# A change to a kernel

A Trainium2 kernel in Tile for eight cores. Each change is traced through the code before it is run; then its result is given, and at the end why.

## The inputs

From the reference program:

~~~python
D_MODEL = 1024
BATCH = 1
SEQ = 512
DEPTH = 1
GRID_W = 64
CTX_LEN = 256
HEAD_DIM = 64
ROPE_THETA = 10000.0
NORM_EPS = 1e-6
Q_BLOCK = 128
DIFF_HEADS = 4
DIFF_V_DIM = 2 * HEAD_DIM
DIFF_WIDTH = DIFF_HEADS * DIFF_V_DIM
GQA_Q_HEADS = 8
GQA_KV_HEADS = 2
GQA_GROUP = GQA_Q_HEADS // GQA_KV_HEADS
GQA_WIDTH = GQA_Q_HEADS * HEAD_DIM
MIX_WIDTH = DIFF_WIDTH + GQA_WIDTH
GQA_KV_WIDTH = GQA_KV_HEADS * HEAD_DIM
IN_COLS = 3 * DIFF_WIDTH + GQA_WIDTH + 2 * GQA_KV_WIDTH
_IN_SPLITS = (DIFF_WIDTH, 2 * DIFF_WIDTH, 3 * DIFF_WIDTH,
              3 * DIFF_WIDTH + GQA_WIDTH, 3 * DIFF_WIDTH + GQA_WIDTH + GQA_KV_WIDTH)
PEER_HEADS = 8
PEER_N_KEYS = 128
PEER_N_EXPERTS = PEER_N_KEYS * PEER_N_KEYS
PEER_QUERY_DIM = 256
PEER_HALF = PEER_QUERY_DIM // 2
PEER_TOPK = 16
PEER_CHUNK = 128
kernel_name = "hymba_diffattn_gqa_peer_dit"
_drawn_inputs = setup_float32
def setup_float32(seed: int = 0) -> dict:
    key = jax.random.key(0)
    ks = jax.random.split(key, 24)
    D = D_MODEL
    nrm = lambda k, shape, s: jax.random.normal(k, shape, jnp.float32) * s
    return {
        "x": nrm(ks[0], (BATCH, SEQ, D), 1.0),
        "c": nrm(ks[1], (BATCH, D), 1.0),
        "ctx": nrm(ks[2], (BATCH, CTX_LEN, D), 1.0),
        "c_ctx": nrm(ks[3], (D,), 1.0),
        "w_mod": nrm(ks[4], (DEPTH, D, 6 * D), 0.5 * D ** -0.5),
        "b_mod": nrm(ks[5], (DEPTH, 6 * D), 0.01),
        "norm1_g": 1.0 + nrm(ks[6], (DEPTH, D), 0.02),
        "norm2_g": 1.0 + nrm(ks[7], (DEPTH, D), 0.02),
        "w_in": nrm(ks[8], (DEPTH, D, IN_COLS), D ** -0.5),
        "w_out": nrm(ks[9], (DEPTH, MIX_WIDTH, D), MIX_WIDTH ** -0.5),
        "diff_lq1": nrm(ks[10], (DEPTH, HEAD_DIM), 0.1),
        "diff_lk1": nrm(ks[11], (DEPTH, HEAD_DIM), 0.1),
        "diff_lq2": nrm(ks[12], (DEPTH, HEAD_DIM), 0.1),
        "diff_lk2": nrm(ks[13], (DEPTH, HEAD_DIM), 0.1),
        "diff_subln_g": 1.0 + nrm(ks[14], (DEPTH, DIFF_V_DIM), 0.02),
        "gqa_q_norm_g": 1.0 + nrm(ks[15], (DEPTH, HEAD_DIM), 0.02),
        "gqa_k_norm_g": 1.0 + nrm(ks[16], (DEPTH, HEAD_DIM), 0.02),
        "peer_wq": nrm(ks[17], (DEPTH, D, PEER_HEADS * PEER_QUERY_DIM), D ** -0.5),
        "peer_subkeys": nrm(ks[18], (DEPTH, PEER_HEADS, 2, PEER_N_KEYS, PEER_HALF), PEER_HALF ** -0.5),
        "peer_u": nrm(ks[19], (DEPTH, PEER_N_EXPERTS, D), D ** -0.5),
        "peer_v": nrm(ks[20], (DEPTH, PEER_N_EXPERTS, D), (PEER_HEADS * PEER_TOPK) ** -0.5),
        "final_norm_g": 1.0 + nrm(ks[21], (D,), 0.02),
    }
def setup_float32(seed=0):
    import zlib
    import numpy as np
    out = dict(_drawn_inputs(seed))
    spreads = {}
    factors = {'b_mod': 5.908,
     'norm1_g': 8.0,
     'norm2_g': 8.0,
     'diff_lq1': 8.0,
     'diff_lq2': 4.989,
     'diff_subln_g': 8.0,
     'gqa_q_norm_g': 8.0,
     'gqa_k_norm_g': 8.0,
     'peer_wq': 3.715,
     'peer_subkeys': 3.704,
     'peer_u': 4.157,
     'peer_v': 3.704,
     'final_norm_g': 2.743}
    for name, (base, spread) in spreads.items():
        noise = np.random.default_rng([zlib.crc32(name.encode()), seed]).standard_normal(out[name].shape)
        drawn = base * np.exp(spread * noise) if base else spread * noise
        out[name] = __import__('jax').numpy.asarray(drawn.astype(out[name].dtype))
    for name, factor in factors.items():
        out[name] = (out[name] * factor).astype(out[name].dtype)
    return out
def setup_inputs():
    return {k: jnp.asarray(v).astype(jnp.bfloat16) for k, v in setup_float32(0).items()}
~~~

## The kernel

This version passes the check below. Parts that the changes do not touch are left out, as marked.

~~~python
import contextlib
import math
import ml_dtypes
import numpy as np
import concourse.bass as bass
from concourse import mybir
BF = mybir.dt.bfloat16
F16 = mybir.dt.float16
F32 = mybir.dt.float32
U32 = mybir.dt.uint32
I32 = mybir.dt.int32
AF = mybir.ActivationFunctionType
OP = mybir.AluOpType
AX = mybir.AxisListType
EPS = 1e-6
LIMIT = 171008
KEEP = ("x1T", "h2", "gfr", "qT", "wq")
def input_shard_spec():
    eight = ("core_a", "core_b", "hbm")
    return {
        "peer_wq": (None, None, eight),
        "peer_subkeys": (None, eight, None, None, None),
        "peer_u": (None, eight, None),
        "peer_v": (None, eight, None),
    }
# ... lines 26 to 42 left out
def kernel(tc, ins, outs):
    nc = tc.nc
    V, S, P, T, SY = nc.vector, nc.scalar, nc.gpsimd, nc.tensor, nc.sync
# ... lines 46 to 52 left out
    iota = np.tile(np.arange(128, dtype=np.float32), (128, 1))
    iota16 = np.tile(np.repeat(np.arange(16, dtype=np.float32), 16), (128, 1))
# ... lines 55 to 59 left out
    with contextlib.ExitStack() as st:
        cp = st.enter_context(tc.sbuf_pool(name="cp", bufs=1))
        fx = st.enter_context(tc.sbuf_pool(name="fx", bufs=1))
        wk = st.enter_context(tc.sbuf_pool(name="wk", bufs=2))
        ps = st.enter_context(tc.psum_pool(name="ps", bufs=1))
        def bank(shape, dt, name, tag="b"):
            return ps.tile(shape, dt, name=name, tag=tag, bufs=2)
        def bank2(name):
            return ps.tile([128, 1024], F32, name=name, tag="s2", bufs=2)
        held, freed = [], []
        def big(shape, dt, name):
            size = -(-int(np.prod(shape[1:])) * mybir.dt.size(dt) // 32) * 32
            if size <= 600 or name in KEEP:
                return fx.tile(shape, dt, name=name)
            spots = {0, LIMIT - size} | {b for _, b, _ in held} | {a - size for a, _, _ in held if a >= size}
            spots |= {e for pair in freed for e in pair}
            best = None
            for lo in spots:
                hi = lo + size
                if hi > LIMIT or any(a < hi and lo < b for a, b, _ in held):
                    continue
                age = max([n + 1 for n, (a, b) in enumerate(freed) if a < hi and lo < b], default=0)
                key = (age, lo if size > 2100 else -lo, lo)
                if best is None or key < best:
                    best = key
            assert best is not None, (name, size, sorted(held))
            lo = best[2]
            held.append((lo, lo + size, name))
            return cp.tile(shape, dt, name=name, offset=lo)
        def done(*names):
            for n in names:
                for h in [x for x in held if x[2] == n]:
                    held.remove(h)
                    freed.append(h[:2])
# ... lines 94 to 100 left out
        yr = [big([128, 1024], BF, f"yr{q}") for q in range(4)]
        shared = [mod1[:], mod2[:], oR[:], hT[0][:], hT[1][:]] + [t[:] for t in cr + Gr + pr + yr]
        cc = st.enter_context(tc.collective(replica_groups=[list(range(8))], shared_outs=shared, sems=27))
        sem = list(cc.sems)
        def send(dst, src, i, **kw):
            inc = cc.remote_dma_broadcast_einops(dst, src, remote_sem=sem[i], **kw)
            cc.wait_inc(sem[i], inc, acquire=[dst])
# ... lines 108 to 112 left out
        S.dma_start(out=rows[0:8, :], in_=ins["c"][0].rearrange("(k p) -> k p", p=128))
        S.dma_start(out=rows[8:16, :], in_=ins["c_ctx"][:].rearrange("(k p) -> k p", p=128))
        bcst_t = big([128, 1536], BF, "bcst_t")
        S.dma_start(out=bcst_t[:, 0:128], in_=bcst_d[:, 0:128])
        wm1 = big([128, 8, 256], BF, "wm1")
        SY.dma_start(out=wm1[:], in_=ins["w_mod"][0].rearrange("(k p) n -> p k n", p=128)[:, :, bass.ds(pid * 256, 256)])
        xn = [big([128, 2, 1024], BF, f"xn{i}") for i in range(3)]
        P.dma_start(out=rows[16:64, :], in_=ins["b_mod"][0].rearrange("(k p) -> k p", p=128))
        P.dma_start(out=rows[64:72, :], in_=ins["norm1_g"][0].rearrange("(k p) -> k p", p=128))
        SY.dma_start(out=xn[0][:], in_=ins["ctx"][0].rearrange("(q p) d -> p q d", p=128))
        x_src = ins["x"][0].rearrange("(q p) d -> p q d", p=128)
        SY.dma_start(out=xn[1][:, 0, :], in_=x_src[:, 0, :])
        idb = bcst_t[:, 0:128]
# ... lines 126 to 131 left out
        QL = big([128, 4, 2, 128], F16, "QL")
        P.memset(QL[:], 0.0)
        def rsqrt_mean(dst, src, n):
            S.activation(dst, src, AF.Ln, scale=1.0 / n, bias=epst[: dst.shape[0], :])
            S.activation(dst, dst, AF.Exp, scale=-0.5)
# ... lines 137 to 145 left out
        CV = big([128, 8, 2, 2], F16, "CV")
# ... lines 147 to 150 left out
        for j in range(2):
            for k in range(8):
                T.matmul(mps[:, j, :, :], lhsT=wm1[:, k, j * 128 : (j + 1) * 128], rhs=CV[:, k, :, :], start=(k == 0), stop=(k == 7))
        def keep_warm(n, rhs, lhsT):
            warm = bank([128, 512], F32, "warm", tag="s2")
            for _ in range(n):
                T.matmul(warm[:], lhsT=lhsT, rhs=rhs, start=True, stop=True)
# ... lines 158 to 162 left out
        wi = big([128, 8, 448], BF, "wi")
        w_in = ins["w_in"][0].rearrange("(k p) n -> p k n", p=128)
        V.tensor_copy(wi[:, 0, 0:1], mine1[:, 0:1])
        rope = big([128, 2, 2, 4, 64], F32, "rope")
        rope_src = rope_d[:, :].rearrange("p (g a q d) -> p g a q d", g=2, a=2, q=4)
        gqk = big([128, 2, 64], BF, "gqk")
        for lo, n, off in ((0, 64, pid * 64 + 512), (64, 64, (pid // 4) * 64 + 2048), (128, 64, pid * 64), (192, 64, pid * 64 + 1536),
                           (256, 128, (pid // 2) * 128 + 1024), (384, 64, (pid // 4) * 64 + 2176)):
            SY.dma_start(out=wi[:, :, lo : lo + n], in_=w_in[:, :, bass.ds(off, n)])
            if lo == 192:
                SY.dma_start(out=rope[:, 1], in_=rope_src[:, 1])
                SY.dma_start(out=gqk[:, 0, :], in_=ins["gqa_q_norm_g"][0].partition_broadcast(128))
                SY.dma_start(out=gqk[:, 1, :], in_=ins["gqa_k_norm_g"][0].partition_broadcast(128))
            if lo == 64:
                SY.dma_start(out=xn[1][:, 1, :], in_=x_src[:, 1, :])
                SY.dma_start(out=xn[2][:], in_=x_src[:, 2:4, :])
        idh = big([128, 128], F16, "idh")
        V.tensor_copy(idh[:], idb)
        SY.dma_start(out=rope[:, 0], in_=rope_src[:, 0])
        wm2 = big([128, 8, 512], BF, "wm2")
        for i in range(2):
            SY.dma_start(out=wm2[:, 4 * i : 4 * i + 4, :],
                         in_=ins["w_mod"][0].rearrange("(k p) n -> p k n", p=128)[:, 4 * i : 4 * i + 4, bass.ds(pid * 512 + 2048, 512)])
        SY.dma_start(out=rows[72:80, :], in_=ins["norm2_g"][0].rearrange("(k p) -> k p", p=128))
        SY.dma_start(out=rows[80:81, :], in_=ins["diff_subln_g"][:, :])
        lamv = big([128, 4, 64], BF, "lamv")
        for i, n in enumerate(("diff_lq1", "diff_lk1", "diff_lq2", "diff_lk2")):
            SY.dma_start(out=lamv[:, i, :], in_=ins[n][0].partition_broadcast(128))
        xo = big([64, 1024], BF, "xo")
        xrr = ins["x"][0].rearrange("(q r t) d -> q r t d", q=4, r=8)
        for q in range(4):
            SY.dma_start(out=xo[q * 16 : (q + 1) * 16, :], in_=xrr[q, bass.ds(pid, 1), :, :].rearrange("r t d -> (r t) d"))
        skn = big([128, 2, 128], BF, "skn")
        SY.dma_start(out=skn[:], in_=ins["peer_subkeys"][0, 0].rearrange("a n d -> n a d"))
        gfw = big([128, 128], BF, "gfw")
        for g in range(8):
            SY.dma_start(out=gfw[g * 16 : (g + 1) * 16, :], in_=ins["final_norm_g"][g * 128 : (g + 1) * 128].partition_broadcast(16))
        wo = big([128, 8, 1024], BF, "wo")
        for i in range(4):
            SY.dma_start(out=wo[:, 2 * i : 2 * i + 2, :], in_=ins["w_out"][0].rearrange("(k p) n -> p k n", p=128)[:, 2 * i : 2 * i + 2, :])
        wq = big([128, 8, 256], BF, "wq")
        SY.dma_start(out=wq[:], in_=ins["peer_wq"][0].rearrange("(k p) n -> p k n", p=128))
        cst_t = big([128, 256], F32, "cst_t")
        SY.dma_start(out=cst_t[:], in_=cst_d[:, :])
        SY.dma_start(out=bcst_t[:, 128:1536], in_=bcst_d[:, 128:1536])
        idf = cst_t[:, 0:128]
        blk8 = cst_t[:, 128:256]
        xT = big([128, 8, 768], BF, "xT")
        ss = big([128, 6], F32, "ss")
        rs = big([128, 6], F32, "rs")
        def sq(q):
            junk = wk.tile([128, 1024], BF, name="junk", bufs=1)
            S.activation(junk[:], xn[q // 2][:, q % 2, :], AF.Square, accum_out=ss[:, q : q + 1])
        def xtrans(q):
            xp = bank([128, 8, 128], BF, "xp", tag="u")
            for k in range(8):
                T.transpose(xp[:, k, :], xn[q // 2][:, q % 2, k * 128 : (k + 1) * 128], idb)
            return xp
        def xcopy(q, xp, copy):
            copy(xT[:, :, q * 128 : (q + 1) * 128], xp[:])
        def gram(dst, q):
            for k in range(8):
                xq = xT[:, k, q * 128 : (q + 1) * 128]
                T.matmul(dst, lhsT=xq, rhs=xq, start=(k == 0), stop=(k == 7))
        def diag(q, src):
            junkd = wk.tile([128, 128], BF, name="junkd", bufs=1)
            V.scalar_tensor_tensor(junkd[:], src, 1.0, idb, op0=OP.mult, op1=OP.mult, accum_out=ss[:, q : q + 1])
        def ln_mean(dst, src):
            S.activation(dst, src, AF.Ln, scale=1.0 / 1024, bias=epst[:])
        xcopy(0, xtrans(0), V.tensor_copy)
        sq(0)
        sq(1)
        xcopy(1, xtrans(1), S.copy)
        rp2 = bank([128, 72], BF, "rp2")
        T.transpose(rp2[:], rows[0:72, :], idb[0:72, 0:72])
        V.tensor_copy(cols[:, 16:72], rp2[:, 16:72])
        bm = cols[:, 16:64]
# ... lines 240 to 242 left out
        A = big([128, 8, 2], F32, "A")
        AH = big([128, 8, 2], F32, "AH")
        AL = big([128, 8, 2], F32, "AL")
        B = big([128, 8, 2], F32, "B")
        SH = big([128, 8, 2, 2], F16, "SH")
# ... lines 248 to 251 left out
        V.tensor_copy(SH[:, :, :, 0], B[:])
        V.tensor_scalar_mul(AL[:], A[:], 2097153.0)
        V.tensor_sub(SH[:, :, :, 1], B[:], SH[:, :, :, 0])
        V.tensor_sub(AH[:], AL[:], A[:])
        V.tensor_sub(AH[:], AL[:], AH[:])
        V.tensor_sub(AL[:], A[:], AH[:])
        FH = [big([128, 8, 128], F16, f"FH{i}") for i in range(3)]
        FL = [big([128, 8, 128], F16, f"FL{i}") for i in range(3)]
        FV = [big([128, 8, 192], F16, f"FV{i}") for i in range(2)]
        def fold_hi(i, c0, w, ks):
            for k in ks:
                V.tensor_scalar_mul(FH[i][:, k, :], wi[:, k, c0 : c0 + 128], AH[:, k, w : w + 1])
        def fold_act(i, c0, w, ks):
            for k in ks:
                S.activation(FL[i][:, k, :], wi[:, k, c0 : c0 + 128], AF.Copy, scale=AL[:, k, w : w + 1])
        def fold(i, c0, w):
            fold_hi(i, c0, w, range(8))
            for k in range(0, 8, 2):
                V.tensor_scalar_mul(FL[i][:, k, :], wi[:, k, c0 : c0 + 128], AL[:, k, w : w + 1])
            fold_act(i, c0, w, range(1, 8, 2))
        shp = bank([128, 4, 2, 2], F32, "shp")
        shs = big([128, 4, 2], F32, "shs")
# ... lines 274 to 276 left out
        COL = (0, 128, 256, 320)
        def shift(b0, b1):
            for b in range(b0, b1):
                for k in range(8):
                    T.matmul(shp[:, b, :, :], lhsT=wi[:, k, COL[b] : COL[b] + 128], rhs=SH[:, k, :, :], start=(k == 0), stop=(k == 7))
        def shift_evac(b0, b1):
            V.tensor_reduce(shs[:, b0:b1, :], shp[:, b0:b1, :, :], axis=AX.X, op=OP.add)
            V.tensor_copy(shx[:, 0, b0:b1, :], shs[:, b0:b1, :])
            V.tensor_sub(shx[:, 1, b0:b1, :], shs[:, b0:b1, :], shx[:, 0, b0:b1, :])
        def spread(dst, parts):
            for w, b, o in parts:
                i0 = 64 if b == 3 else 0
                for a in range(2):
                    T.matmul(dst[:, o : o + 128 - i0], lhsT=shx[:, a, b, w : w + 1].to_broadcast([128, 128]), rhs=idh[:, i0:128], start=(a == 0), stop=(a == 1))
        fold(1, 0, 1)
        xcopy(2, xp2, S.copy)
        del xp2
        keep_warm(2, xn[0][:, 0, 0:512], idb)
        shift(0, 1)
        xp3 = xtrans(3)
# ... lines 297 to 299 left out
        CT = big([128, 2, 4, 2, 64], F32, "CT")
        ST = big([128, 2, 4, 2, 64], F32, "ST")
# ... lines 302 to 308 left out
        for g in (1, 0):
# ... lines 310 to 312 left out
            P.tensor_mul(ST[:, g, :, 1, :], rope[:, g, 1, :, :], gkf[:, 1, g : g + 1, :].to_broadcast([128, 4, 64]))
        def fold_v(w, k0, k1):
            P.tensor_mul(FV[w][:, k0:k1, :], wi[:, k0:k1, 256:448], A[:, k0:k1, w].unsqueeze(2).to_broadcast([128, k1 - k0, 192]))
        done("xn0", "xn1", "xn2", "rope")
        Y = big([128, 2, 4, 2, 64], F32, "Y")
        Yc = big([128, 2, 2, 64], F32, "Yc")
        VV = big([128, 6, 192], F16, "VV")
        ssg = big([128, 10], F32, "ssg")
        rsg = big([128, 10], F32, "rsg")
        Z = big([128, 2, 4, 2, 64], F32, "Z")
        t2 = big([128, 2, 4, 2, 64], F32, "t2")
        sqc = big([128, 2, 64], F32, "sqc")
        QH = big([128, 4, 2, 2, 64], F16, "QH")
        KN = big([128, 6, 2, 2, 64], F16, "KN")
        KT = [big([128, 768], F16, f"KT{hd}") for hd in range(2)]
        QHT = [big([128, 2, 512], F16, f"QT{hd}") for hd in range(2)]
        PK, PQ, PV = [None] * 2, [None] * 2, [None] * 3
        def project(dst, q, parts):
            for n_, W_ in enumerate(parts):
                for k in range(8):
                    T.matmul(dst, lhsT=xT[:, k, q * 128 : (q + 1) * 128], rhs=W_[:, k, :],
                             start=(n_ == 0 and k == 0), stop=(n_ == len(parts) - 1 and k == 7))
        fh = lambda t: t.rearrange("p h d -> p (h d)")
        def split_k(sl, Zk, E=V):
            S.copy(KN[:, sl, :, 0, :], Zk)
            E.tensor_sub(KN[:, sl, :, 1, :], Zk, KN[:, sl, :, 0, :])
        def trans_k(lo, n, copy):
            kp = bank([128, 2, n * 128], F16, "kp", tag="u")
            for hd in range(2):
                for j in range(n):
                    T.transpose(kp[:, hd, j * 128 : (j + 1) * 128], KN[:, lo + j, hd, :, :].rearrange("p a d -> p (a d)"), idh[:])
            for hd in range(2):
                (copy or (S.copy if hd else V.tensor_copy))(KT[hd][:, lo * 128 : (lo + n) * 128], kp[:, hd, :])
        def split_q_hi(sl):
            zf = Z[:, 0, sl, :, :].rearrange("p q h d -> p (q h) d")
            qh = QH[:, sl, :, :, :].rearrange("p q h a d -> p (q h) a d")
            for a in range(2):
                S.copy(qh[:, :, a, :], zf)
        def split_q_lo(sl):
            V.tensor_sub(QL[:, sl, :, 0:64], Z[:, 0, sl, :, :], QH[:, sl, :, 0, :])
        def trans_q(a):
            qps = bank([128, 2, 2, 256], F16, "qp", tag="u" if a else "b")
            for hd in range(2):
                qp = qps[:, hd, :, :]
                for j in range(2):
                    T.transpose(qp[:, 0, j * 128 : (j + 1) * 128], QH[:, 2 * a + j, hd, :, :].rearrange("p a d -> p (a d)"), idh[:])
                    T.transpose(qp[:, 1, j * 128 : (j + 1) * 128], QL[:, 2 * a + j, hd, :], idh[:])
            return qps
        def evac_q(a, qps):
            for hd in range(2):
                (S.copy if hd else V.tensor_copy)(QHT[hd][:, :, a * 256 : (a + 1) * 256], qps[:, hd, :, :])
        def rope_views(g, j):
            sl = slice(2 * j, 2 * j + 2)
            f = lambda t: t[:, g, sl, :, :].rearrange("p q h d -> p (q h d)")
            hv = lambda t: f(t).rearrange("p (a h i) -> p a h i", h=2, i=16)
            return sl, f, hv
        sqxs = {}
        def rope_t2(g, j):
            sl, f, hv = rope_views(g, j)
            sqx = sqxs[g, j] = wk.tile([128, 2, 64], F32, name="sqx", bufs=2)
            S.activation(sqx[:], Y[:, g, sl, 1, :], AF.Square)
            V.tensor_mul(hv(t2)[:, :, 0, :], hv(Y)[:, :, 1, :], hv(ST)[:, :, 0, :])
            V.tensor_mul(hv(t2)[:, :, 1, :], hv(Y)[:, :, 0, :], hv(ST)[:, :, 1, :])
        def rope_red(g, j, o):
            V.tensor_reduce(ssg[:, o : o + 2], sqxs[g, j][:], axis=AX.X, op=OP.add)
        def rope_swap(g, j, o):
            rope_t2(g, j)
            rope_red(g, j, o)
        def rope_mul(g, j, E=V):
            sl, f, hv = rope_views(g, j)
            E.tensor_mul(f(Z), f(Y), f(CT))
        def rope_add(g, j, E=V):
            sl, f, hv = rope_views(g, j)
            E.tensor_add(f(Z), f(Z), f(t2))
        def rope_sum(g, j):
            rope_mul(g, j)
            rope_add(g, j)
        def rope_norm(g, j, o, E=V):
            Zg = Z[:, g, 2 * j : 2 * j + 2, 1, :]
            E.tensor_mul(Zg, Zg, rsg[:, o : o + 2].unsqueeze(2).to_broadcast([128, 2, 64]))
        def rs_norm(o, n):
            rsqrt_mean(rsg[:, o : o + n], ssg[:, o : o + n], 64)
        def evac(g, j):
            src, off = (PK[j], shb_k[:, 0, :]) if g else (PQ[j], shb_v[:, 0:128])
            (PK if g else PQ)[j] = None
            for i in range(2):
                q = 2 * j + i
                V.scalar_tensor_tensor(fh(Y[:, g, q, :, :]), src[:, i * 128 : (i + 1) * 128], rs[:, 2 + q : 3 + q], off, op0=OP.mult, op1=OP.add)
        def project_v(t):
            if PV[t // 2] is None:
                PV[t // 2] = bank([128, 384], F32, "pv")
            project(PV[t // 2][:, (t % 2) * 192 : (t % 2 + 1) * 192], t, (FV[1 if t < 2 else 0],))
        def evac_v(t):
            o = 320 if t < 2 else 128
            V.scalar_tensor_tensor(VV[:, t, :], PV[t // 2][:, (t % 2) * 192 : (t % 2 + 1) * 192], rs[:, t : t + 1],
                                   shb_v[:, o : o + 192], op0=OP.mult, op1=OP.add)
            if t % 2:
                PV[t // 2] = None
        def mod2_part(mps2, j):
            for k in range(8):
                T.matmul(mps2[:, j, :], lhsT=wm2[:, k, j * 128 : (j + 1) * 128], rhs=CV[:, k, :, 0], start=(k == 0), stop=(k == 7))
        shift_evac(0, 1)
        PKc = bank([128, 768], F32, "pkc", tag="s2")
        for q in range(2):
            project(PKc[:, q * 128 : (q + 1) * 128], q, (FH[1], FL[1]))
        PK[0] = bank([128, 256], F32, "pk0", tag="s2")
        sq(4)
        for q in (2, 3):
            gram(PKc[:, q * 128 + 256 : q * 128 + 384], q)
        for q in (2, 3):
            diag(q, PKc[:, q * 128 + 256 : q * 128 + 384])
        project(PK[0][:, 0:128], 2, (FH[0], FL[0]))
        sk = bank([128, 256], F32, "sk")
        spread(sk, ((0, 0, 0), (1, 0, 128)))
        rsqrt_mean(rs[:, 0:4], ss[:, 0:4], 1024)
        S.copy(shb_k[:].rearrange("p w n -> p (w n)"), sk[:])
        xp4 = xtrans(4)
        project(PK[0][:, 128:256], 3, (FH[0], FL[0]))
        xp5 = xtrans(5)
        xcopy(4, xp4, S.copy)
        for q in range(2):
            V.scalar_tensor_tensor(fh(Yc[:, q, :, :]), PKc[:, q * 128 : (q + 1) * 128], rs[:, q : q + 1], shb_k[:, 1, :], op0=OP.mult, op1=OP.add)
        evac(1, 0)
        del PKc
        S.activation(sqc[:], Yc[:, :, 1, :], AF.Square)
        xcopy(5, xp5, V.tensor_copy)
        del xp4, xp5
        shift(1, 4)
        rope_t2(1, 0)
        shift_evac(1, 4)
        rope_red(1, 0, 4)
        V.tensor_reduce(ssg[:, 6:8], sqc[:], axis=AX.X, op=OP.add)
        sq(5)
        fold_hi(2, 128, 0, range(0, 8))
        rs_norm(4, 4)
        rsqrt_mean(rs[:, 4:6], ss[:, 4:6], 1024)
        fold_act(2, 128, 0, range(0, 5))
        for k in range(5, 8):
            P.tensor_scalar_mul(FL[2][:, k, :], wi[:, k, 128:256], AL[:, k, 0:1])
        PK[1] = bank([128, 256], F32, "pk1", tag="u")
        for q in (2, 3):
            project(PK[1][:, (q - 2) * 128 : (q - 1) * 128], 2 + q, (FH[0], FL[0]))
        sv = bank([128, 512], F32, "sv")
        spread(sv, ((0, 1, 0), (0, 2, 128), (0, 3, 256), (1, 2, 320), (1, 3, 448)))
        evac(1, 1)
        rope_mul(1, 0, P)
        rope_add(1, 0, P)
        rope_norm(1, 0, 4, P)
        P.tensor_mul(Yc[:, :, 1, :], Yc[:, :, 1, :], rsg[:, 6:8].unsqueeze(2).to_broadcast([128, 2, 64]))
        P.tensor_mul(Yc[:, :, 1, :], Yc[:, :, 1, :], gkf[:, 0, 1:2, :].to_broadcast([128, 2, 64]))
        rope_t2(1, 1)
        split_k(slice(2, 4), Z[:, 1, 0:2, :, :], P)
        rope_mul(1, 1)
        rope_add(1, 1)
        rope_red(1, 1, 8)
        S.copy(shb_v[:], sv[:])
        rs_norm(8, 2)
        split_k(slice(0, 2), Yc[:], P)
        del sv, sk
        for k in range(0, 8, 2):
            fold_v(0, k, k + 2)
        PQ[0] = bank([128, 256], F32, "pq0", tag="u")
        for q in range(2):
            project(PQ[0][:, q * 128 : (q + 1) * 128], 2 + q, (FH[2], FL[2]))
        PQ[1] = bank([128, 256], F32, "pq1", tag="s2")
        for q in range(2):
            project(PQ[1][:, q * 128 : (q + 1) * 128], 4 + q, (FH[2], FL[2]))
        evac(0, 0)
        rope_norm(1, 1, 8)
        rope_t2(0, 0)
        rope_red(0, 0, 0)
        rope_mul(0, 0)
        rope_add(0, 0)
        S.copy(KN[:, 4:6, :, 0, :], Z[:, 1, 2:4, :, :])
        rs_norm(0, 2)
        rope_norm(0, 0, 0)
        split_q_hi(slice(0, 2))
        V.tensor_sub(KN[:, 4:6, :, 1, :], Z[:, 1, 2:4, :, :], KN[:, 4:6, :, 0, :])
        split_q_lo(slice(0, 2))
        trans_k(0, 4, None)
        keep_warm(2, xT[:, 0, 0:512], idb)
        trans_k(4, 2, V.tensor_copy)
        for k in range(0, 8, 2):
            fold_v(1, k, k + 2)
        qps = trans_q(0)
        evac_q(0, qps)
        del qps
        evac(0, 1)
        lam_init = 0.8 - 0.6 * math.exp(0.0)
        pre = bank([128, 896], BF, "pre")
        T.transpose(pre[:, 0:81], rows[0:81, :], idb[0:81, 0:81])
        xop = pre[:, 96:608].rearrange("p (k t) -> p k t", k=8)
        for k in range(8):
            T.transpose(xop[:, k, :], xo[:, k * 128 : (k + 1) * 128], idb[0:64, 0:64])
        for a in range(2):
            T.transpose(pre[:, 608 + a * 128 : 736 + a * 128], skn[:, a, :], idb)
        rope_t2(0, 1)
        rope_red(0, 1, 2)
        rs_norm(2, 2)
        rope_mul(0, 1)
        V.tensor_copy(cols[:, 72:81], pre[:, 72:81])
        n2 = cols[:, 72:80]
        subg = big([128, 1], F32, "subg")
        V.tensor_scalar_mul(subg[:], cols[:, 80:81], 1.0 - lam_init)
        xoT = big([128, 8, 64], BF, "xoT")
        S.copy(xoT[:].rearrange("p k t -> p (k t)"), pre[:, 96:608])
        skT = big([128, 2, 128], BF, "skT")
        S.copy(skT[:].rearrange("p a n -> p (a n)"), pre[:, 608:864])
        del pre, xop
        done("FH0", "FH1", "FH2", "FL0", "FL1", "FL2")
# ... lines 523 to 527 left out
        def score(u):
            hd, q = u % 2, u // 2
            sp = sps[u] = bank2("sp")
            for a in range(2):
                lq = QHT[hd][:, a, q * 128 : (q + 1) * 128]
                T.matmul(sp[:, 0:512], lhsT=lq, rhs=KT[hd][:, 0:512], start=(a == 0), stop=(a == 1))
                T.matmul(sp[:, 512:768], lhsT=lq, rhs=KT[hd][:, 512:768], start=(a == 0), stop=(a == 1))
        def soft(u):
            sp = sps.pop(u)
            nm = wk.tile([128, 1], F32, name="nm", bufs=4)
            V.tensor_reduce(nm[:], sp[:, 0:768], axis=AX.X, op=OP.max, negate=True)
            sm = wk.tile([128, 1], F32, name="sm", bufs=6)
            S.activation(pts[u % 4][:], sp[:, 0:768], AF.Exp, bias=nm[:], accum_out=sm[:])
            st_[u] = sm
        def ptrans(u):
            pp = pps[u] = bank([128, 768], F16, "pp", tag="u")
            for kt in range(6):
                T.transpose(pp[:, kt * 128 : (kt + 1) * 128], pts[u % 4][:, kt * 128 : (kt + 1) * 128], idh[:])
        def pcopy(u):
            (S.copy if u == 2 else V.tensor_copy)(pTs[u % 3][:], pps.pop(u)[:])
            V.reciprocal(st_[u][:], st_[u][:])
        def values(u):
            hd, q = u % 2, u // 2
            c0, c1 = (0, 128) if hd == 0 else (128, 192)
            op_ = bank([128, 128], F32, "op_")
            for kt in range(6):
                T.matmul(op_[:, 0 : c1 - c0], lhsT=pTs[u % 3][:, kt * 128 : (kt + 1) * 128], rhs=VV[:, kt, c0:c1], start=(kt == 0), stop=(kt == 5))
            S.activation(osb[:, q, c0:c1], op_[:, 0 : c1 - c0], AF.Copy, scale=st_[u][:])
        lpr = big([128, 2, 64], F32, "lpr")
        ls = big([128, 2], F32, "ls")
# ... lines 558 to 560 left out
        def lam(step):
# ... lines 562 to 569 left out
            elif step == 3:
                idw = idb.rearrange("p (r s t) -> p r s t", r=4, s=2)
                V.scalar_tensor_tensor(pick32[:].rearrange("p (r t) -> p r t", r=4), idw[:, :, 1, :], nlam[:], idw[:, :, 0, :], op0=OP.mult, op1=OP.add)
            elif step == 4:
# ... lines 574 to 584 left out
        rope_norm(0, 1, 2)
        split_q_hi(slice(2, 4))
        evac_v(4)
        evac_v(5)
        split_q_lo(slice(2, 4))
        score(2)
        ptrans(0)
# ... lines 592 to 603 left out
        for t in range(4):
            evac_v(t)
        done("xT", "wi", "FV0", "FV1")
        u_src = ins["peer_u"][0].rearrange("(i p) d -> p i d", p=128)
        uT, uns = {}, []
        def u_load(c, after=None):
            uns.append(big([128, 2, 1024], BF, f"un{c}"))
            if after is not None:
                P.tensor_copy(uns[c][:, 0, 0:1], after)
            SY.dma_start(out=uns[c][:], in_=u_src[:, c * 2 : c * 2 + 2, :])
        ups = {}
        def u_mm(i):
            up = ups[i] = bank([128, 8, 128], BF, "up", tag="u")[:]
            for k in range(8):
                T.transpose(up[:, k, :], uns[i // 2][:, i % 2, k * 128 : (k + 1) * 128], idb)
        pairs = {}
        def u_half(i):
            j = i % 2
            pair = pairs.pop(i) if j else bank([128, 2, 8, 128], BF, "up2", tag="s2")
            if not j:
                pairs[i + 1] = pair
            ups[i] = pair[:, j, :, :]
            for k in range(8):
                T.transpose(pair[:, j, k, :], uns[i // 2][:, j, k * 128 : (k + 1) * 128], idb)
        def u_pair(i):
            u_half(i)
            u_half(i + 1)
        def u_copy(i, eng):
            if i // 2 not in uT:
                uT[i // 2] = big([128, 8, 256], BF, f"uT{i // 2}")
            eng(uT[i // 2][:, :, (i % 2) * 128 : (i % 2 + 1) * 128], ups.pop(i))
            if i % 2 == 1:
                done(f"un{i // 2}")
# ... lines 637 to 661 left out
        del mps2
        u_half(2)
        u_copy(2, V.tensor_copy)
        values(6)
        values(7)
        send(oR[:], osb[:].rearrange("p q d -> p (q d)"), 2, rearrange="R (S p) f -> S (R p) f")
        done("KN", "QH", "QL", "KT0", "KT1", "QT0", "QT1", "VV", "pt0", "pt1", "pt2", "pt3", "pT0", "pT1", "pT2")
        done("CT", "ST", "Y", "Yc", "Z", "t2", "sqc", "gkf", "shb_k", "shb_v", "wm2")
        for c in range(4, 8):
            u_load(c, osb[:, 0, 0:1])
        u_mm(0)
        u_copy(0, V.tensor_copy)
        u_half(3)
        u_copy(3, S.copy)
        u_mm(1)
        u_copy(1, V.tensor_copy)
        u_mm(4)
        oRv = oR[:].rearrange("p (q d) -> p q d", q=4)
# ... lines 680 to 690 left out
        OT = big([128, 2, 4, 4, 16], F16, "OT")
# ... lines 692 to 698 left out
        iox = big([128, 128, 16], BF, "iox")
        P.tensor_copy(iox[:], bcst_t[:, 1408:1536].unsqueeze(2).to_broadcast([128, 128, 16]))
        ebase = big([128, 16], F32, "ebase")
        P.memset(ebase[:], math.e)
        xps_ = [bank([128, 4, 64], F32, "xps_") for _ in range(2)]
        def out_proj(part):
            for dt in range(8):
                for h in range(4):
                    T.matmul(xps_[dt // 4][:, dt % 4, :], lhsT=wo[:, part * 4 + h, dt * 128 : (dt + 1) * 128], rhs=OT[:, part, :, h, :],
                             start=(part == 1 and dt % 4 == 0 and h == 0), stop=(part == 0 and dt % 4 == 3 and h == 3))
        out_proj(1)
        u_half(6)
        u_copy(5, V.tensor_copy)
        rsd = big([128, 256], F32, "rsd")
        rsqrt_mean(rsd[:], dsp, 128)
        u_copy(4, S.copy)
        V.scalar_tensor_tensor(OT[:, 0, :, :, :].rearrange("p q h t -> p (q h t)"), odf, subg[:],
                               rsd[:], op0=OP.mult, op1=OP.mult)
        out_proj(0)
        del dp, odf, dsp, dps
        m2 = big([128, 32], F32, "m2")
        V.tensor_add(m2[:], mod2[:].rearrange("p r f -> p (r f)"), bm[:, 16:48])
        g1, B2, g2 = m2[:, 0:8], m2[:, 8:16], m2[:, 24:32]
        reps = big([128, 8, 16], F32, "reps")
        P.tensor_copy(reps[:], g2.unsqueeze(2).to_broadcast([128, 8, 16]))
        A2 = big([128, 8], F32, "A2")
        V.scalar_tensor_tensor(A2[:], m2[:, 16:24], 1.0, n2, op0=OP.add, op1=OP.mult)
        x1T = big([128, 8, 64], F32, "x1T")
        sq1 = big([128, 8, 64], BF, "sq1")
        xa = big([128, 8, 64], F32, "xa")
        xst = big([128, 4, 8, 16], F32, "xst")
        halves = [slice(0, 4), slice(4, 8)]
        for i, hs in enumerate(halves):
            V.tensor_mul(x1T[:, hs, :], xps_[i][:], g1[:, hs].unsqueeze(2).to_broadcast([128, 4, 64]))
            V.tensor_add(x1T[:, hs, :], x1T[:, hs, :], xoT[:, hs, :])
            S.activation(sq1[:, hs, :], x1T[:, hs, :], AF.Square)
        del xps_
        u_half(7)
        u_half(8)
        P.tensor_copy(xst[:], x1T[:].rearrange("p g (q t) -> p q g t", q=4))
        V.tensor_mul(xa[:], x1T[:], A2[:].unsqueeze(2).to_broadcast([128, 8, 64]))
        s1p = bank([128, 64], F32, "s1p")
        for k in range(8):
            T.matmul(s1p[:], lhsT=ones[:], rhs=sq1[:, k, :], start=(k == 0), stop=(k == 7))
        u_half(9)
        rs2 = big([128, 64], F32, "rs2")
        rsqrt_mean(rs2[:], s1p[:], 1024)
        h2 = big([128, 8, 64], F16, "h2")
        for i, hs in enumerate(halves):
            V.tensor_mul(xa[:, hs, :], xa[:, hs, :], rs2[:].unsqueeze(1).to_broadcast([128, 4, 64]))
            V.tensor_add(h2[:, hs, :], xa[:, hs, :], B2[:, hs].unsqueeze(2).to_broadcast([128, 4, 64]))
            send(hT[i][:], h2[:, hs, :].rearrange("p k t -> p (k t)"), (3, 24)[i], repeat="R p f -> S p R f")
        done("wo", "osb", "xoT", "OT", "sqd", "rsd", "sq1", "xa", "xo")
        act = big([128, 4, 16, 128], BF, "act")
        xpg = bank([128, 4, 128], F32, "xpg")
        for q in range(4):
            T.transpose(xpg[:, q, :], xst[:, q, :, :].rearrange("p g t -> p (g t)"), idf)
        gfp = bank([128, 128], F32, "gfp")
        T.transpose(gfp[:], reps[:].rearrange("p g t -> p (g t)"), idf)
        u_mm(10)
        u_mm(11)
        u_copy(6, S.copy)
        u_copy(7, S.copy)
        x1g = big([128, 4, 128], F32, "x1g")
        S.copy(x1g[:], xpg[:])
        u_copy(8, V.tensor_copy)
        u_pair(12)
        gfr = big([128, 128], F32, "gfr")
        S.copy(gfr[:], gfp[:])
        u_copy(9, V.tensor_copy)
        u_copy(10, S.copy)
        u_copy(11, V.tensor_copy)
        def hk(k):
            return hT[k // 4][:, :, k % 4 * 64 : (k % 4 + 1) * 64]
        qT = big([128, 2, 4, 8, 16], F16, "qT")
        qps_ = [bank([128, 8, 4, 16], F32, "qp_") for _ in range(2)]
        def queries(half):
            for a in range(2):
                for k in range(4 * half, 4 * half + 4):
                    T.matmul(qps_[a][:], lhsT=wq[:, k, a * 128 : (a + 1) * 128], rhs=hk(k), start=(k == 0), stop=(k == 7))
        queries(0)
        u_pair(14)
        for i in range(12, 16, 2):
            u_copy(i, S.copy)
            u_copy(i + 1, V.tensor_copy)
        queries(1)
        for a in range(2):
            qp_ = qps_[a]
            (S.copy if a else V.tensor_copy)(qT[:, a, :, :, :].rearrange("p q r t -> p r q t"), qp_[:])
        del qp_, qps_
        scs, tops, parts = {}, {}, {}
        def route_scores(q):
            sc = bank([128, 2, 128], F32, "sc")
            for a in range(2):
                T.matmul(sc[:, a, :], lhsT=qT[:, a, q, :, :].rearrange("p r t -> p (r t)"), rhs=skT[:, a, :], start=True, stop=True)
            scs[q] = sc
        def route_top(q):
            sc = scs[q]
            v16 = wk.tile([128, 2, 16], F32, name="v16")
            ix = wk.tile([128, 2, 16], U32, name="ix")
            w1 = wk.tile([128, 2, 128], F32, name="w1", bufs=1)
# ... lines 800 to 811 left out
        def route_pairs(q):
            v16, ix = tops[q]
            ixf = wk.tile([128, 2, 16], BF, name="ixf")
            V.tensor_copy(ixf[:], ix[:])
            cand = wk.tile([128, 16, 16], F32, name="cand")
# ... lines 817 to 819 left out
            best = wk.tile([128, 16], F32, name="best")
            pos = wk.tile([128, 16], U32, name="pos")
            w2 = wk.tile([128, 256], F32, name="w2")
# ... lines 823 to 827 left out
            ex = wk.tile([128, 16], F32, name="ex")
            zs = wk.tile([128, 1], F32, name="zs")
            V.tensor_scalar(ex[:], best[:], best[:, 0:1], None, op0=OP.subtract)
            P.tensor_tensor(ex[:], ebase[:], ex[:], op=OP.pow)
            ab = wk.tile([128, 2, 16], U32, name="ab")
            V.tensor_scalar(ab[:, 0, :], pos[:], 4, None, op0=OP.logical_shift_right)
            V.tensor_scalar(ab[:, 1, :], pos[:], 15, None, op0=OP.bitwise_and)
            abf = wk.tile([128, 2, 16], BF, name="abf")
            V.tensor_copy(abf[:], ab[:])
            ct = wk.tile([128, 3, 16], BF, name="ct")
            eq = wk.tile([128, 2, 16, 16], BF, name="eq")
# ... lines 839 to 844 left out
        def route_gate(q):
            ct, ex, zs = parts[q]
            V.tensor_reduce(zs[:], ex[:], axis=AX.X, op=OP.add)
            V.reciprocal(zs[:], zs[:])
            V.tensor_scalar_mul(ct[:, 2, :], ex[:], zs[:])
        def route_send(q):
            ct = parts[q][0]
            tp = bank([16, 3, 128], BF, "tp")
            for a in range(3):
                T.transpose(tp[:, a, :], ct[:, a, :], idb)
            cto = wk.tile([16, 3, 128], BF, name="cto", bufs=4)
            V.tensor_copy(cto[:], tp[:])
            send(cr[q][:], cto[:], 4 + q, rearrange="R k c (S t) -> S (R k) c t")
        hot = {}
        def one_hot(q):
            At = big([128, 128, 16], BF, f"At{q}")
            Bt = big([128, 128, 16], BF, f"Bt{q}")
            bc = lambda c: cr[q][:, c, :].unsqueeze(1).to_broadcast([128, 128, 16])
            V.tensor_tensor(Bt[:], iox[:], bc(1), op=OP.is_equal)
            V.tensor_tensor(At[:], iox[:], bc(0), op=OP.is_equal)
            hot[q] = At, Bt, big([128, 8, 16, 16], BF, f"Gs{q}")
        def one_hot_gate(q):
            At = hot[q][0]
            V.tensor_tensor(At[:], At[:], cr[q][:, 2, :].unsqueeze(1).to_broadcast([128, 128, 16]), op=OP.mult)
        def gates(q, part, n):
            At, Bt, Gs = hot[q]
            for g in range(part * n, part * n + n, n):
                gps = bank2("gps")[:].rearrange("p (t f) -> p t f", t=8) if n == 8 else bank([128, 4, 128], F32, "gps4", tag="u")[:]
                for t in range(n):
                    T.matmul(gps[:, t, :], lhsT=Bt[:, :, g + t], rhs=At[:, :, g + t], start=True, stop=True)
                S.copy(Gs[:, :, :, g : g + n].rearrange("p s i t -> p t (s i)"), gps)
            if part == 16 // n - 1:
                send(Gr[q][:], Gs[:].rearrange("p s i t -> p s (i t)"), 8 + q, rearrange="R p S f -> S p R f")
                done(f"At{q}", f"Bt{q}", f"Gs{q}")
# ... lines 879 to 881 left out
        def expert_mm(i, k0, k1):
            ap_ = aps[i] = aps.get(i) or bank([128, 8, 4, 16], F32, "ap_", tag="u")
            for k in range(k0, k1):
                T.matmul(ap_[:], lhsT=uT[i // 2][:, k, (i % 2) * 128 : (i % 2 + 1) * 128], rhs=hk(k), start=(k == 0), stop=(k == 7))
        def expert_act(i):
            S.activation(act[:, :, i, :].rearrange("p q (r t) -> p r q t", t=16), aps.pop(i)[:], AF.Gelu)
            if i % 2 == 0:
                t = big([128, 2, 1024], BF, f"vt{i // 2}")
                S.copy(t[:, 0, 0:1], act[:, 0, i, 0:1])
                SY.dma_start(out=t[:], in_=v_src[:, i : i + 2, :])
                vt.append(t)
            else:
                done(f"uT{i // 2}")
        Ws = {}
        def weigh(q, lo, hi):
            if lo == 0:
                Ws[q] = big([128, 16, 128], BF, f"W{q}")
            V.tensor_mul(Ws[q][:, lo:hi, :].rearrange("p i (r t) -> p i r t", t=16),
                         act[:, q, lo:hi, :].rearrange("p i (r t) -> p i r t", t=16),
                         Gr[q][:].rearrange("p r (i t) -> p i r t", t=16)[:, lo:hi])
# ... lines 902 to 944 left out
        g2d = tc.dram_tile([8, 128], F32, name="g2d")
        SY.dma_start(out=g2d[:, :], in_=gfr[0:128:16, :])
        g2row = big([128, 1024], F32, "g2row")
        SY.dma_start(out=g2row[:], in_=g2d[:, :].rearrange("g f -> (g f)").partition_broadcast(128))
        ysum = {}
        add = big([128, 4, 128], F32, "add")
        def finish_sum(q):
            ys = wk.tile([128, 1], F32, name="ys")
            ysq = wk.tile([128, 128], F32, name="ysq")
            if q < 3:
                y = wk.tile([128, 128], F32, name="y")
                V.tensor_add(add[:], pr[q][:, 0:4, :], pr[q][:, 4:8, :])
                V.tensor_add(add[:, 0:2, :], add[:, 0:2, :], add[:, 2:4, :])
                V.tensor_add(y[:], add[:, 0, :], add[:, 1, :])
                V.tensor_mul(y[:], y[:], gfr[:])
                V.tensor_add(y[:], y[:], x1g[:, q, :])
                V.scalar_tensor_tensor(ysq[:], y[:], 1.0, y[:], op0=OP.mult, op1=OP.mult, accum_out=ys[:])
                ysum[q] = y, ys
            else:
                rp_ = bank([128, 128], F32, "rp_")
                T.matmul(rp_[:], lhsT=idf, rhs=x1g[:, q, :], start=True, stop=False)
                for g in range(8):
                    T.matmul(rp_[:], lhsT=rselb[:, g, :], rhs=pr[q][:, g, :], start=False, stop=(g == 7))
                S.activation(ysq[:], rp_[:], AF.Square, accum_out=ys[:])
                yg = wk.tile([128, 128], F32, name="y")
                V.tensor_mul(yg[:], rp_[:], gfw[:])
                ysum[q] = yg, ys
        def finish_norm(q):
            y, ys = ysum[q]
            yp = bank([128, 1], F32, "yp")
            T.matmul(yp[:], lhsT=blk8, rhs=ys[:], start=True, stop=True)
            yr_s = wk.tile([128, 1], F32, name="yr_s")
            rsqrt_mean(yr_s[:], yp[:], 1024)
            yo = wk.tile([128, 128], BF, name="yo")
            if q < 3:
                V.scalar_tensor_tensor(yo[:], y[:], yr_s[:], gfw[:], op0=OP.mult, op1=OP.mult)
            else:
                S.mul(yo[:], y[:], yr_s[:])
            if q < 3:
                send(yr[q][:], yo[:], 20 + q, repeat="R (g p) f -> S (R p) (g f)", sizes={"g": 8})
                SY.dma_start(out=out[0, q * 128 : (q + 1) * 128, :], in_=yr[q][:])
            else:
                for i, e in enumerate((SY, S)):
                    part = yr[q][:, 512 * i : 512 * i + 512]
                    send(part, yo[64 * i : 64 * i + 64, :], 23 + 3 * i, repeat="R (g p) f -> S (R p) (g f)", sizes={"g": 4})
                    e.dma_start(out=out[0, q * 128 : (q + 1) * 128, 512 * i : 512 * i + 512], in_=part)
        def out_mm(q, i, c, w, dst):
            T.matmul(dst, lhsT=Ws[q][:, i, :], rhs=vt[i // 2][:, i % 2, c : c + w], start=(i == 0), stop=(i == 15))
        def out_send(c, w, src, k):
            pb = wk.tile([128, 512], BF, name="pb", bufs=4)
            V.tensor_mul(pb[:, 0:w], src, g2row[:, c : c + w])
            send(pr[3][:, c // 128 : (c + w) // 128, :].rearrange("p g f -> p (g f)"), pb[:, 0:w], k, rearrange="R (S p) f -> S (R p) f")
        for n in range(7):
            q, h = n // 2, n % 2
            vp = bank([128, 512], F32, "vp", tag="s2")
            for i in range(16):
                step = 16 * n + i
                if step == 8:
                    weigh(1, 0, 16)
                    route_pairs(3)
                    route_gate(3)
                if step == 42:
                    route_send(3)
                if step in (44, 86):
                    weigh(2 + step // 86, 0, 16)
                if step == 44:
                    one_hot(3)
                    one_hot_gate(3)
                if step in (46, 78, 104):
                    finish_sum(step // 30 - 1)
                if step in (20, 24, 28, 32):
                    gates(2, (step - 20) // 4, 4)
                if step in (64, 68, 72, 76):
                    gates(3, (step - 64) // 4, 4)
                if step in (72, 92):
                    finish_norm(step // 30 - 2)
                out_mm(q, i, h * 512, 512, vp[:])
            if q < 3:
                pb = wk.tile([128, 512], BF, name="pb", bufs=4)
                S.copy(pb[:], vp[:])
                send(pr[q][64 * h : 64 * h + 64, :, :], pb[:], 12 + n, rearrange="R (S t) (g f) -> S (g t) R f", sizes={"g": 4})
            else:
                out_send(0, 512, vp[:], 18)
        for c, w, k in ((512, 384, 19), (896, 128, 25)):
            vp = bank([128, 512], F32, "vp", tag="s2")
            for i in range(16):
                if c == 512 and i == 3:
                    finish_norm(2)
                out_mm(3, i, c, w, vp[:, 0:w])
            out_send(c, w, vp[:, 0:w], k)
        finish_sum(3)
        finish_norm(3)
        ms.__exit__(None, None, None)
~~~

## The check

Each version is built for the chip and then run in the instruction-level simulator with its race detector on. The run must end, and the outputs must be finite and agree with the reference within bounds. A version can fail by a data race, a semaphore race, a deadlock, NaN or inf, wrong values, a read of memory that it has not written, or a refusal by the build. The simulator fills memory that was never written with NaN and refuses most reads of bytes that still belong to an earlier tile. Tile gives a tile its slot at its first write; tiles of one tag take their slots in the order in which the code first writes them, while other ready work may be reordered; a deadlock over slots is found when the kernel is built.

## Change 1, to the kernel above

~~~diff
--- before.py
+++ after.py
@@ -714,6 +714,7 @@
         u_copy(4, S.copy)
         V.scalar_tensor_tensor(OT[:, 0, :, :, :].rearrange("p q h t -> p (q h t)"), odf, subg[:],
                                rsd[:], op0=OP.mult, op1=OP.mult)
+        u_copy(6, S.copy)
         out_proj(0)
         del dp, odf, dsp, dps
         m2 = big([128, 32], F32, "m2")
@@ -740,7 +741,9 @@
         s1p = bank([128, 64], F32, "s1p")
         for k in range(8):
             T.matmul(s1p[:], lhsT=ones[:], rhs=sq1[:, k, :], start=(k == 0), stop=(k == 7))
-        u_half(9)
+            if k == 3:
+                u_half(9)
+        u_copy(7, V.tensor_copy)
         rs2 = big([128, 64], F32, "rs2")
         rsqrt_mean(rs2[:], s1p[:], 1024)
         h2 = big([128, 8, 64], F16, "h2")
@@ -757,16 +760,15 @@
         T.transpose(gfp[:], reps[:].rearrange("p g t -> p (g t)"), idf)
         u_mm(10)
         u_mm(11)
-        u_copy(6, S.copy)
-        u_copy(7, S.copy)
+        u_copy(8, S.copy)
+        u_copy(9, S.copy)
+        u_pair(12)
         x1g = big([128, 4, 128], F32, "x1g")
         S.copy(x1g[:], xpg[:])
-        u_copy(8, V.tensor_copy)
-        u_pair(12)
+        u_pair(14)
         gfr = big([128, 128], F32, "gfr")
         S.copy(gfr[:], gfp[:])
-        u_copy(9, V.tensor_copy)
-        u_copy(10, S.copy)
+        u_copy(10, V.tensor_copy)
         u_copy(11, V.tensor_copy)
         def hk(k):
             return hT[k // 4][:, :, k % 4 * 64 : (k % 4 + 1) * 64]
@@ -777,7 +779,6 @@
                 for k in range(4 * half, 4 * half + 4):
                     T.matmul(qps_[a][:], lhsT=wq[:, k, a * 128 : (a + 1) * 128], rhs=hk(k), start=(k == 0), stop=(k == 7))
         queries(0)
-        u_pair(14)
         for i in range(12, 16, 2):
             u_copy(i, S.copy)
             u_copy(i + 1, V.tensor_copy)
@@ -982,7 +983,8 @@
                 S.mul(yo[:], y[:], yr_s[:])
             if q < 3:
                 send(yr[q][:], yo[:], 20 + q, repeat="R (g p) f -> S (R p) (g f)", sizes={"g": 8})
-                SY.dma_start(out=out[0, q * 128 : (q + 1) * 128, :], in_=yr[q][:])
+                if q < 2:
+                    SY.dma_start(out=out[0, q * 128 : (q + 1) * 128, :], in_=yr[q][:])
             else:
                 for i, e in enumerate((SY, S)):
                     part = yr[q][:, 512 * i : 512 * i + 512]
@@ -994,6 +996,7 @@
             pb = wk.tile([128, 512], BF, name="pb", bufs=4)
             V.tensor_mul(pb[:, 0:w], src, g2row[:, c : c + w])
             send(pr[3][:, c // 128 : (c + w) // 128, :].rearrange("p g f -> p (g f)"), pb[:, 0:w], k, rearrange="R (S p) f -> S (R p) f")
+            return pb
         for n in range(7):
             q, h = n // 2, n % 2
             vp = bank([128, 512], F32, "vp", tag="s2")
@@ -1031,7 +1034,9 @@
                 if c == 512 and i == 3:
                     finish_norm(2)
                 out_mm(3, i, c, w, vp[:, 0:w])
-            out_send(c, w, vp[:, 0:w], k)
+            pb = out_send(c, w, vp[:, 0:w], k)
+        S.copy(yr[3][0:1, 0:1], pb[0:1, 0:1])
+        S.dma_start(out=out[0, 256:384, :], in_=yr[2][:])
         finish_sum(3)
         finish_norm(3)
         ms.__exit__(None, None, None)
~~~

### Trace

1. The hunks in order.
   - H1: `u_copy(6, S.copy)` before `out_proj(0)`. It reads half 0 of PSUM pair (6,7), tag "s2", and makes `uT3`.
   - H2: `u_half(9)` inside the `s1p` loop after k=3, then `u_copy(7, V.tensor_copy)`. Tag "b" is left open; half 1 of pair (8,9) is written and `un3` is freed early.
   - H3: copies 8 and 9 on S, with `u_pair(12)` and `u_pair(14)` around `x1g` and `gfr`; copy 10 moves to V. Tags "s2" and "u".
   - H4: `u_pair(14)` is removed after `queries(0)`.
   - H5: the store of `yr[2]` leaves `finish_norm(2)`.
   - H6: `out_send` returns `pb`.
   - H7: `S.copy(yr[3][0:1, 0:1], pb[0:1, 0:1])`, then the `yr[2]` store on S, both before `finish_sum(3)`.

2. H1: is `ups[6]` set, and is there space? `u_half(6)` comes before `rsd` and sets `ups[6]` and `pairs[7]`, so the name exists. Each half holds 8*128*2 = 2048 bytes, one bank, so S reads one bank while `u_half(7)` later writes the next. `uT3` takes 8*256*2 = 4096 bytes before `wo` is given back. The large live tiles then are roughly `wo` 16384, `un3` to `un7` 20480, `uT0` to `uT2` 12288, `Gr` 16384, `pr` and `yr` 16384, `hT` 8192, and some 20 KiB of others: far below 171008. Space closes with wide room.

3. H1, neighbours on S: could copy 6 stall behind a transpose that needs later S work? `u_half(6)` precedes it in the code, and its slot request is where it was. Copy 6 follows the read of `odf` by V and the read of `dsp` by `rsqrt_mean`. The next S work, Square of `x1T`, needs `out_proj(0)`, which needs `OT[:, 0]` from V and not S after copy 6. No cycle appears.

4. H2: does `u_half(9)` spoil the open sum in `s1p`? `s1p` is a tag "b" tile; the transposes write half 1 of the (8,9) pair in tag "s2". The Trainium skill on PSUM says a first matmul clears bits only in its own 2 KiB bank and quadrants. The banks differ, so the sums of k=0 to 3 remain when k=4 to 7 add. `pairs.pop(9)` finds the entry that `u_half(8)` made just before. Copy 7 follows `u_half(7)`, finds `ups[7]`, and fills columns 128 to 255 of `uT3`; `done("un3")` then follows both transposes of `un3`. This place holds.

5. H3 and H4: the two "s2" slots. Pair (6,7) is live from `u_half(6)`, pair (8,9) from `u_half(8)`. `u_pair(12)` needs the (6,7) slot, whose last reader is copy 7, earlier in the code. `u_pair(14)` needs the (8,9) slot; copies 8 and 9 precede it. Then copies 12 to 15 follow. No more than two pairs are live.

6. H3, tags "u" and "b". `u_mm(10)` and `u_mm(11)` take the two "u" slots; their copies on V precede `queries(0)`, and no "u" tile is requested between. `xpg` and `gfp` take the "b" slots; their readers are `S.copy(x1g[:], xpg[:])` and `S.copy(gfr[:], gfp[:])`, both before `queries(0)` writes its two "b" tiles. On S the order is copies 8, 9, `x1g`, `gfr`, and each waits only on transposes emitted before it. Copies 8, 9, 10 and 11 each occur once, so `ups.pop` never misses. `uT4` and `uT5` still get both halves before `expert_mm`.

7. H5: does the removal lose an output? For q=2 the guard `if q < 2` skips the store; H7 stores `out[0, 256:384, :]` once from `yr[2]`. `finish_norm(2)` runs at i=3 of the c=512 loop, so its `send` and `wait_inc(..., acquire=[dst])` stand before the moved store. Rows 256 to 383 are disjoint from the last store at 384 to 511. ScalarE may issue a plain DMA. Nothing is missing there.

8. H6 and H7, the source. The last `out_send` has c=896, w=128, k=25. `V.tensor_mul(pb[:, 0:w], ...)` writes element [0,0] before `S.copy` reads it; the copy is bf16 SBUF to bf16 SBUF, legal. There are four `pb` slots and no later `pb` is requested, so the reference kept in `pb` blocks nothing.

9. H7, the destination: who else writes `yr[3][0:1, 0:1]`? `yr` is in `shared`, so peers write it. In `finish_norm(3)` the send with i=0 goes to columns 0 to 511 with `repeat="R (g p) f -> S (R p) (g f)"`: 64 source rows are 4 groups of 16, and sender R fills rows 16R to 16R+15. So sender 0 writes row 0, column 0, on every core. The local `S.copy` on cores 1 to 7 writes the same two bytes.

10. Is core 0's write ordered after core 3's `S.copy`, for example? On core 3, Tile makes core 3's own send, which names the same dst, follow `S.copy`; that send fills rows 48 to 63, not row 0. Core 0 sends after its `finish_sum(3)`, which needs `pr[3]` from every core, including core 3's send on `sem[25]`. That send reads core 3's `pb` after `V.tensor_mul`; `S.copy` also reads `pb` after the same multiply. They are two siblings of one producer: the send does not wait for `S.copy`, which is emitted later. Thus core 0's write descends from the multiply on core 3 but not from its copy.

11. Does another signal close it? `wait_inc(sem[23], inc, acquire=[dst])` on core 3 comes after `S.copy` locally, but it waits for the arriving write; it does not hold core 0 back. The moved store, `finish_sum(3)` and the Square on core 3 send nothing that core 0 needs before its own yr[3] send. Any readiness given when `tc.collective(...)` was opened lies far before `S.copy`. Printed lines show no per-send readiness; whether the builder adds one inside `remote_dma_broadcast_einops` is not visible. The Trainium skill states that engines are unsynchronized unless a semaphore joins them, so S being early in practice is timing only.

12. Was `yr[3]` safe before? Its only printed writers were sends, and each sender owned its own 16 rows, so no pair overlapped. The new copy is the first local compute write into a shared output, and it lies in another sender's row on seven cores.

13. Weighing: the transpose moves should hold in slots, banks, names and space, and the moved store keeps its data. The fault to expect is the pair of writes to `yr[3][0, 0]`, local ScalarE against core 0's remote DMA, with no printed order between them. Arrival is usually much later than the copy, so values would probably come out right; the race detector is what should object. The remaining doubt is a hidden ready handshake per send.

Verdict before the run: it fails with a data race (chance of passing: 30 in 100).

### Result

The version failed with a data race.

~~~text
concourse.bass_interp.WorkerRaceCondition: Worker process crashed during simulation: 2 (exit code 1), 3 (exit code 1), 4 (exit code 1), 5 (exit code 1), 6 (exit code 1), 7 (exit code 1), 8 (exit code 1)
Worker 2 raised bass_rust.RaceCondition: Multi-core race on yr3_126: prior op issued by core 1, current op issued by core 0 (detected on core 1)
WRITE(yr3_126) without proper synchronization with prior op WRITE(yr3_126) which is core 1 Activation instruction #139, but this WRITE is only synchronized with core 1 Activation instructions through #138.
Prior Instruction I-2262 : ACT TensorCopy wait:S[DVE_88]>=316 out=[dt.bfloat16@yr3_126_set:[[1024, 1], [1, 1]]] in=[dt.bfloat16@pb_2258_set:[[512, 1], [1, 1]]]  update:S[Activation_88]++1 layer=timed_kernel
Current Instruction I-2286 :  PL RemoteDMABroadcastHostgenTriggerAnt wait:S[Activation_88]>=140 out=[dt.bfloat16@yr3_126_set:[[1024, 128], [1, 512]]] in=[dt.bfloat16@yo_2284_set:[[128, 64], [1, 128]]] contiguous_bytes=256 remote_sem=124 remote_sem_name=collective_23_88 local_sem_update=SyncUpdate(sync_type='semaphore', id=150, ant_name='DMAHOSTGEN2_88', update_mode='sem-add-imm', update_value=16, update_reg=None) src_stride_d=0 src_stride_i=4194304 src_stride_j=262144 dst_stride_s=4194304 dst_stride_i=256 dst_stride_j=262144 dim_i=4 dim_j=16 dst_shared=False cce=0 cce_dtype=0 replica_group_siz [cut]
Prior Instruction Traceback:
File "kernel.py", line 1038, in kernel
S.copy(yr[3][0:1, 0:1], pb[0:1, 0:1])
Current Instruction Traceback:
File "kernel.py", line 1041, in kernel
finish_norm(3)
File "kernel.py", line 991, in finish_norm
send(part, yo[64 * i : 64 * i + 64, :], 23 + 3 * i, repeat="R (g p) f -> S (R p) (g f)", sizes={"g": 4})
~~~

## Trying a fix

Steps 9 and 10 found it: core 0's send I-2286 on `collective_23` knows core 1's Activation work only through #138, while `S.copy` into `yr3_126`, I-2262, is #139. The copy needs a destination that no peer writes; `junkd`, local and never read, supplies one without space.

~~~diff
--- before.py
+++ after.py
@@ -1036,5 +1036,6 @@
                 out_mm(3, i, c, w, vp[:, 0:w])
             pb = out_send(c, w, vp[:, 0:w], k)
-        S.copy(yr[3][0:1, 0:1], pb[0:1, 0:1])
+        hold = wk.tile([128, 128], BF, name="junkd", bufs=1)
+        S.copy(hold[0:1, 0:1], pb[0:1, 0:1])
         S.dma_start(out=out[0, 256:384, :], in_=yr[2][:])
         finish_sum(3)
~~~

No local compute instruction in the printed code then writes `yr[3]`, so senders again own disjoint rows. The copy still reads the last `pb` and stands before the store of `yr[2]` on ScalarE. The `junkd` slot has the same shape, and its last printed use is in `diag`, long before. The risks are a ScalarE order that changes with the scheduler and a second fault hidden by the first; both look small. Chance of passing: 91 in 100.

The patched version passed the check.

The patched version passed, which confirms that the local write to `yr[3]` was the fault; it was not run on a chip. The patch cures it: the copy stays on ScalarE, in the code just before the store of `yr[2]`. It gives up only the direct dependency on the copy of this core's own send into columns 0 to 511 of `yr[3]`; both last sends still read `yo`, which `S.mul` writes on ScalarE and which the code places after the copy. The transpose moves and the moved store passed together, and none was tested alone.

## Why change 1 failed

The rule is that a remote write and every local read or write of the same bytes on the receiver must be ordered, one after the other; the message reports two writes for which this was missing. In the first kernel the printed writers of `yr[3]` were only sends, 16 rows per sender.

On a chip the copy would land long before core 0's rows, which need several later steps, and those rows overwrite the stray element, so likely only the checker objects.

The trace in hindsight. The forecast was right, and steps 9 and 10 decided it. The patched version bears them out: with the copy sent to `junkd`, the rest of the change passed.

One statement is false, though its conclusion stands: step 11 says of `wait_inc(sem[23], inc, acquire=[dst])` that "it waits for the arriving write". The call, as made here, only declares that the semaphore will gain a count and holds no engine; this core's later reads and writes of `dst` wait for the count. The `S.copy` stands earlier in the code, so the count does not order it against the arrival, and the call does not hold core 0 back either.

Step 11's doubt, a hidden readiness per send, is settled: none ordered this pair. Step 2's "some 20 KiB of others" was a guess.

To carry over. When a change adds a local write to a buffer listed in `shared`, work out which sender owns those bytes, and check that the sender's remote write descends from that very instruction, not merely from a sibling that reads the same source, or that the local write itself waits for the count of that remote write.
